# A change to a kernel

A Trainium2 kernel in raw Bass. Each change is traced through the code before it is run; then its result is given, and at the end why.

## The inputs

From the reference program:

~~~python
D_MODEL = 1024
BATCH = 1
SEQ = 512
DEPTH = 2
DA_HEADS = 8
DA_HEAD_DIM = 64
DA_WIDTH = DA_HEADS * 2 * DA_HEAD_DIM
SSD_WIDTH = D_MODEL
SSD_HEAD_DIM = 64
SSD_HEADS = SSD_WIDTH // SSD_HEAD_DIM
SSD_GROUPS = 2
SSD_STATE = 128
SSD_CONV = 4
SSD_CHUNK = 128
SSD_CONV_DIM = SSD_WIDTH + 2 * SSD_GROUPS * SSD_STATE
SW_HEADS = 16
SW_KV_HEADS = 2
SW_GQ = SW_HEADS // SW_KV_HEADS
SW_HEAD_DIM = 64
SW_WIDTH = SW_HEADS * SW_HEAD_DIM
SW_KV_WIDTH = SW_KV_HEADS * SW_HEAD_DIM
WINDOW = 128
Q_BLOCK = 128
EPS = 1e-5
N_EVEN = (DEPTH + 1) // 2
N_ODD = DEPTH // 2
EVEN_IN = 4 * DA_WIDTH + SSD_WIDTH + SSD_CONV_DIM + SSD_HEADS
EVEN_SPLITS = [DA_WIDTH, 2 * DA_WIDTH, 3 * DA_WIDTH, 4 * DA_WIDTH,
               4 * DA_WIDTH + SSD_WIDTH, 4 * DA_WIDTH + SSD_WIDTH + SSD_CONV_DIM]
ODD_IN = 2 * SW_WIDTH + 2 * SW_KV_WIDTH
ODD_SPLITS = [SW_WIDTH, SW_WIDTH + SW_KV_WIDTH, SW_WIDTH + 2 * SW_KV_WIDTH]
DEPTH_2 = 1
HEAD_DIM = 64
SB_HEADS = 4
DSA_HEADS = 4
NSA_HEADS = 4
def setup_inputs(seed=0):
    out = dict(first_inputs(seed))
    for name, value in second_inputs(seed + 1).items():
        if name != "x":
            out[name + "_2"] = value
    return out
def setup_inputs(seed=0):
    import zlib
    import numpy as np
    out = dict(_drawn_inputs(seed))
    spreads = {}
    factors = {'conv_b_a': 2.788,
     'ssd_norm_a': 3.955,
     'lambda_q1_a': 8.0,
     'lambda_k1_a': 8.0,
     'lambda_k2_a': 2.8,
     'subln_a': 6.812,
     'norm_c': 7.126,
     'b_in_c': 4.336,
     'cmp_pos_k_2': 8.0,
     'cmp_pos_v_2': 3.475,
     'norm_mem_q_2': 8.0,
     'norm_mem_kv_2': 6.816,
     'sinks_c': 4.913,
     'norm_ffn_2': 8.0}
    for name, (base, spread) in spreads.items():
        noise = np.random.default_rng([zlib.crc32(name.encode()), seed]).standard_normal(out[name].shape)
        drawn = base * np.exp(spread * noise) if base else spread * noise
        out[name] = __import__('jax').numpy.asarray(drawn.astype(out[name].dtype))
    for name, factor in factors.items():
        out[name] = (out[name] * factor).astype(out[name].dtype)
    return out
~~~

## The kernel

This version passes the check below. Parts that the changes do not touch are left out, as marked.

~~~python
import math
from contextlib import ExitStack
import concourse.bass as bass
import numpy as np
from concourse import mybir
F32 = mybir.dt.float32
F32R = mybir.dt.float32r
ALU = mybir.AluOpType
ACT = mybir.ActivationFunctionType
AXX = mybir.AxisListType.X
P = 128
D = 1024
S = 512
NT = S // P
# ... lines 15 to 23 left out
NFF = FF // P
N_CMP = 31
EPS_A = 1e-5
# ... lines 27 to 62 left out
def build(nc, w_dram, x_dram, mem_dram, const_dram, cols_dram, rows_dram, big_dram, out_dram):
    ctx = ExitStack()
    with ctx:
# ... lines 66 to 76 left out
        def sb(name, shape, line=8):
# ... lines 78 to 96 left out
        ps = ctx.enter_context(nc.psum_tensor("ps", [P, 8, 512], F32))
# ... lines 98 to 126 left out
        ss = small[:, 0:64]
        ms = small[:, 64:128]
# ... lines 129 to 140 left out
        def stream(sp, n_cut):
            end = min(cut_before[0] + n_cut + RAW, N_UNITS)
            for u in range(issued[0], end):
                if u >= RAW:
                    sp.wait_ge(lo_ready, u - RAW + 1)
                sp.dma_start(raw[:, u % RAW, :], w_dram[u]).then_inc(raw_loaded[u % RAW], 16)
            issued[0] = max(issued[0], end)
# ... lines 148 to 168 left out
                def _(sp):
                    for s in old_sems:
                        sp.sem_clear(s)
                    for p in parts:
                        p.sync(sp)
                    stream(sp, n_cut)
                    for p in parts:
                        p.store(sp)
                @block.tensor
                def _(pe):
                    for p in parts:
                        for _ in p.pe(pe) or ():
                            pass
                @block.scalar
                def _(act):
                    for p in parts:
                        for _ in p.act(act) or ():
                            pass
                @block.vector
                def _(dve):
                    for p in parts:
                        for _ in p.dve(dve) or ():
                            pass
                @block.gpsimd
                def _(pool):
                    for p in parts:
                        p.pool(pool)
            end_stage(n_cut)
        def end_stage(n_cut):
            cut_before[0] += n_cut
            first_unit[0] = cut_before[0] - 1
            for s in old_sems:
                nc.release_semaphore(s)
            old_sems.clear()
        class Part:
            cuts = 0
            def sync(self, sp):
                pass
            def store(self, sp):
                pass
            def pe(self, pe):
                pass
            def act(self, act):
                pass
            def dve(self, dve):
                pass
            def pool(self, pool):
                pass
# ... lines 217 to 220 left out
        tables_loaded = sem("tables_loaded")
# ... lines 222 to 224 left out
        class Setup(Part):
            def sync(self, sp):
                for t in range(NT):
                    sp.dma_start(x[:, t, :], x_dram[t * P:(t + 1) * P, :]).then_inc(x_tile[t], 16)
            def act(self, act):
                act.dma_start(consts[:, 0:P], const_dram[:, 0:P]).then_inc(const_loaded, 16)
                act.dma_start(cols[:, :], cols_dram).then_inc(small_loaded, 16)
                act.dma_start(rows[:, :], rows_dram.partition_broadcast(P)).then_inc(small_loaded, 16)
            def pe(self, pe):
                pe.wait_ge(const_loaded, 16)
            def dve(self, dve):
                dve.memset(neg_half, -0.5).then_inc(setup_chain, 1)
            def pool(self, pool):
                pool.wait_ge(setup_chain, 1)
        class Lambda(Part):
            def act(self, act):
                act.wait_ge(lam_dots, 2)
                act.activation(small[:, 334:336], small[:, 332:334], ACT.Exp).then_inc(lam_exps, 1)
                act.activation(small[:, 336:352], row("a_log"), ACT.Exp).then_inc(lam_exps, 1)
                act.wait_ge(tables_loaded, 16)
            def dve(self, dve):
# ... lines 246 to 256 left out
                   .then_inc(setup_chain, 1)
                dve.wait_ge(setup_chain, 4)
                dve.tensor_scalar(neg_lam, small[:, 352:353], LAMBDA_INIT, -1.0, ALU.add, ALU.mult)\
                   .then_inc(sub_ready, 1)
        class Norm(Part):
            def __init__(self, tag, src, nt, eps, gain, xs, ready=None, first=None, tables=False, after=None):
                (self.squared, self.mean, self.rooted, self.scaled, self.turned, self.out_hi, self.out_lo) = (
                    sem(tag + n) for n in ("_squared", "_mean", "_rooted", "_scaled", "_turned", "_out_hi", "_out_lo"))
# ... lines 265 to 267 left out
                self.cuts = 0 if first is None else 1
                if after:
                    after.after = self
            def act(self, act):
                for t in range(self.nt):
                    if self.ready:
                        act.wait_ge(*self.ready(t))
                    act.activation(self.xs[:, t, :], self.src[:, t, :], ACT.Square, scale=D ** -0.5,
                                   accum_out=ss[:, t:t + 1])\
                       .then_inc(self.squared, 1)
                yield
                if self.tables:
                    act.dma_start(consts[:, P:], const_dram[:, P:]).then_inc(tables_loaded, 16)
# ... lines 281 to 287 left out
            def add_eps(self, dve, t):
                dve.wait_ge(self.squared, t + 1)
                dve.tensor_scalar(ms[:, t:t + 1], ss[:, t:t + 1], self.eps, None, ALU.add).then_inc(self.mean, 1)
# ... lines 291 to 294 left out
            def beside(self, dve, t, half):
# ... lines 296 to 317 left out
            def pool(self, pool):
                for t in range(self.nt):
                    pool.wait_ge(self.mean, t + 1)
                    pool.tensor_tensor(rs[:, t:t + 1], ms[:, t:t + 1], neg_half[:, 0:1], ALU.pow)\
                        .then_inc(self.rooted, 1)
# ... lines 323 to 331 left out
        class Projection(Part):
            def __init__(self, tag, stage, jobs, outs, nt=NT, banks=(0, 1, 2, 3, 4, 5, 6, 7), norm=None, low="dve", beside=None):
                self.done, self.out_act, self.out_dve = sem(tag + "_done"), sem(tag + "_out_act"), sem(tag + "_out_dve")
# ... lines 335 to 341 left out
                self.norm, self.low, self.beside = norm, low, beside
                self.widths, self.last_unit = [], []
                u = 0
                for job in jobs:
# ... lines 346 to 348 left out
                        self.last_unit.append(u - 1)
# ... lines 350 to 355 stand in the diff
                    who = self.outs[j][0]
                    n = sum(o[0] == who for o in self.outs[:j + 1])
                    pe.wait_ge(self.out_act if who == "act" else self.out_dve, n)
            def pe(self, pe):
                u, i, n_tok = self.u0, 0, self.nt * P
                for job in self.jobs:
                    if job[0] == "F":
                        self.emptied(pe, i)
                        w = unit(pe, u)
                        for k in range(KD):
                            if self.norm and i == 0:
                                pe.wait_ge(self.norm.out_lo, k + 1)
# ... lines 368 to 373 left out
                        z.then_inc(self.done, 1)
# ... lines 375 to 381 left out
                    for k in range(KD):
                        if k % bk == 0:
                            w = unit(pe, u)
                        for t in range(self.nt):
# ... lines 386 to 390 left out
                            if k == KD - 1:
                                z.then_inc(self.done, 1)
# ... lines 393 to 442 left out
            def pool(self, pool):
                if self.low == "pool":
                    for f in range(1, self.n + 1):
                        cut_low(pool, self.u0 + f)
        class Combine(Part):
            def __init__(self, tag, stage, y, nk, x_back=0, before=None):
                self.done, self.out_dve = sem(tag + "_done"), sem(tag + "_out_dve")
                self.u0, self.y, self.nk, self.x_back, self.before = START[stage], y, nk, x_back, before
                self.cuts = nk - 1
                self.after = None
            def ready(self, t):
                return self.out_dve, 2 * t + 2
            def act(self, act):
                for k in range(1, self.nk):
                    cut_high(act, self.u0 + k)
# ... lines 458 to 493 left out
        class Turn(Part):
            def __init__(self, tag, src, dst, nk, gain=None, gate=None):
                self.turned, self.silued, self.gated, self.out_hi, self.out_lo = (
                    sem(tag + n) for n in ("_turned", "_silued", "_gated", "_out_hi", "_out_lo"))
                self.src, self.dst, self.nk, self.gate, self.silus_issued = src, dst, nk, gate, False
                self.gain = gain or (lambda k: 1.0)
            def pe(self, pe):
                for k in range(self.nk):
                    for t in range(NT):
                        last = pe.transpose(ps[:, k, t * P:(t + 1) * P], self.src(t, k), ident)
                    last.then_inc(self.turned, 1)
# ... lines 505 to 531 left out
            def pool(self, pool):
                for k in range(self.nk if self.gate else 0):
                    pool.wait_ge(self.out_hi, k + 1)
                    pool.tensor_tensor(self.dst(k)[1], self.gate(k), self.dst(k)[0].bitcast(F32),
                                       ALU.subtract).then_inc(self.out_lo, 1)
# ... lines 537 to 542 stand in the diff
            NS = 2
            NP = 4
            LAG = 3 if maps == 2 else 4
            NPT = LAG - 1
            fills = fill.n if fill else 0
            def first_turn(step):
                return min(step, n) * fill.pe_turns // n
# ... lines 550 to 559 left out
            scored, maxed, expd, mixed, turned, pT_out, valued, out_done, dve_chain, esunk, squared = (
                sem(tag + "_" + m) for m in names)
            def score(i, m):
                return ps[:, (i % NS) * maps + m, 0:units[i]["w"]]
            def prob(i, m):
                a = ((i % NP) * maps + m) * 512
                return scr[:, a:a + units[i]["w"]]
            def pT(i):
                a = (i % NPT) * 512
                return big_row[:, a:a + 512] if maps == 2 else scr[:, 2048 + a:2560 + a]
            def stat(first, i, m=None):
# ... lines 571 to 590 stand in the diff
                    for step in range(n + LAG):
                        if step < n:
                            i, u = step, units[step]
                            if i >= NS:
                                pe.wait_ge(expd if u["mask"] is None else maxed, i - NS + 1)
                            for m in range(maps):
# ... lines 597 to 600 left out
                        if 2 <= step < n + 2:
                            i, u = step - 2, units[step - 2]
                            pe.wait_ge(mixed if maps == 2 else expd, i + 1)
# ... lines 604 to 609 left out
                        if step >= LAG:
# ... lines 611 to 617 left out
                                                 u["v"][b], start=b == 0, stop=b == nb - 1)
# ... lines 619 to 626 stand in the diff
                    for step in range(n + (LAG + 2 if squares else 2)):
# ... lines 628 to 649 left out
                        if squares and step >= LAG + 2:
                            i, u = step - LAG - 2, units[step - LAG - 2]
                            act.wait_ge(out_done, i + 1)
                            if i:
                                act.wait_ge(squared, i)
                            act.activation(junk[:, :], u["out"], ACT.Square, accum_out=squares(i))\
# ... lines 656 to 663 stand in the diff
                    def beside_turns(step):
                        return (min(step + 1, n) * lead.turns // n - min(step, n) * lead.turns // n) if lead else 0
                    if lead:
                        next(beside)
# ... lines 668 to 716 left out
                    for _ in filler or ():
# ... lines 718 to 724 stand in the diff
            NP = min(4, (4096 - 2 * width) // (2 * width))
# ... lines 726 to 728 left out
            fills = fill.n if fill else 0
            def first_turn(step):
                return min(step, fill.span or n) * fill.pe_turns // (fill.span or n)
# ... lines 732 to 738 left out
                sem(tag + "_" + m) for m in names)
# ... lines 740 to 748 left out
            def stat(first, i, m=None):
# ... lines 750 to 769 stand in the diff
                    for step in range(n + LAG):
                        if step < n:
                            i, u = step, units[step]
                            if i >= NS:
                                pe.wait_ge(expd if u["mask"] is None else maxed, i - NS + 1)
# ... lines 775 to 809 left out
                        if joint:
                            for _ in range(pe_turns(step, 1)):
# ... lines 812 to 819 stand in the diff
                    for step in range(n + 2):
                        if rest and step in (3, 5):
                            rest.later_act(act, 11 + (step - 3) // 2)
                        for _ in range(turns(step)):
                            next(filler, None)
                        for g, heads_g in enumerate(groups):
# ... lines 826 to 838 left out
                            if step < n:
                                i, u = step, units[step]
                                act.wait_ge(maxed, i + 1)
                                for m in heads_g:
# ... lines 843 to 845 left out
                                    whole = u["mask"] is None
# ... lines 847 to 849 left out
                                if g == ng - 1:
# ... lines 851 to 858 stand in the diff
                    def beside_turns(step):
                        return lead.rounds(step + 1) - lead.rounds(step) if lead else 0
                    if lead:
                        next(beside)
# ... lines 863 to 866 left out
                    for step in range(n + LAG + 1):
# ... lines 868 to 904 left out
                        if fill and step == 0:
                            fill.prepare(dve)
                        for _ in range(turns(step)):
                            next(filler, None)
                        for _ in range(beside_turns(step)):
                            next(beside, None)
                    for _ in filler or ():
# ... lines 912 to 918 stand in the diff
        qT, kT, gT = part(Q, [8, S]), part(K, [8, S]), part(G, [8, S])
        v_tok, z_tok = part(V, [NT, D]), part(Z, [NT, D])
        xbc = part(XBC, [12, S])
        dt_T = small[:, 400:912]
        jobs = [("F",)] * 16 + [("T", 512, 2)] * 4 + [("F",)]
        outs = [("act" if j % 2 == 0 else "dve", "copy", qT[:, j, :], 0.125 * 2.0 ** (j + 1)) for j in range(8)]
        outs += [("act" if j % 2 == 0 else "dve", "copy", kT[:, j, :], 1.0) for j in range(8)]
        for tok, what in ((v_tok, "copy"), (z_tok, "silu")):
            for c in range(2):
                for t in range(NT):
                    who = "act" if what == "silu" or t % 2 == 0 else "dve"
# ... lines 930 to 936 stand in the diff
        fill_a = Projection("in_a2", "in_a2", [("F",)] * 12, outs, banks=(6, 7), low="pool")
        fill_g = Projection("in_a3", "in_a3", [("F",)] * 8, [("dve", "gate", gT[:, j, :], 1.0) for j in range(8)],
                            banks=(2, 3), low="pool")
        tanhed = sem("tanhed")
        units = []
        for h in range(DA_H):
            for t in range(NT):
                w = (t + 1) * P
                units.append(dict(q=[token(qT[m * 64:m * 64 + 64, h, :], t) for m in range(2)],
                                  k=[kT[m * 64:m * 64 + 64, h, 0:w] for m in range(2)], w=w,
# ... lines 947 to 953 stand in the diff
        sl_mean, sl_rooted, sl_scaled, silu_done = (
            sem(m) for m in ("sl_mean", "sl_rooted", "sl_scaled", "silu_done"))
# ... lines 956 to 958 left out
        class GateFill(Part):
            cuts = fill_g.n
# ... lines 961 to 965 left out
            def act_turn(self, act):
# ... lines 967 to 970 left out
                if j >= 0:
                    act.wait_ge(fill_g.done, j + 1)
                    act.activation(gate_a[:, j, :], fill_g.bank(j, S), ACT.Tanh, scale=0.5).then_inc(tanhed, 1)
            def dve_turn(self, dve, j):
                dve.wait_ge(tanhed, j + 1)
                dve.scalar_tensor_tensor(gate_a[:, j, :], gate_a[:, j, :], 1.0, fill_g.bank(j, S), ALU.add, ALU.mult)\
                   .then_inc(fill_g.out_dve, 1)
            started_pe, turns_act = False, 0
        gates = GateFill()
        class DtAndScale(Part):
            def pe(self, pe):
                for t in range(NT):
                    last = pe.transpose(ps[:, 7, t * 16:(t + 1) * 16], dt_T[0:16, t * P:(t + 1) * P],
                                        ident[0:16, 0:16])
                last.then_inc(dt_turned, 1)
                gates.pe_turns(pe, 8)
            def act(self, act):
# ... lines 988 to 992 left out
                gates.act_turn(act)
                for j in range(12):
                    act.activation(xbc[:, j, :], xbc[:, j, :], ACT.Silu).then_inc(silu_done, 1)
            def pool(self, pool):
                pool.wait_ge(sl_mean, 1)
                for t in range(NT):
                    pool.tensor_tensor(rs[:, t * 8:t * 8 + 8], ms[:, t * 8:t * 8 + 8], neg_half[:, 0:8], ALU.pow)\
                        .then_inc(sl_rooted, 1)
                cut_low(pool, fill_g.u0 + 1)
            def scale(self, eng, t):
                eng.wait_ge(sl_rooted, t + 1)
                ya_t = heads_a[:, t * 8:t * 8 + 8, :]
                eng.tensor_tensor(ya_t, ya_t, rs[:, t * 8:t * 8 + 8].unsqueeze(2).broadcast_to([P, 8, P]),
                                  ALU.mult).then_inc(sl_scaled, 1)
            def dve(self, dve):
                v, nabs, relu = small[:, 720:784], small[:, 784:848], small[:, 848:912]
                dve.tensor_scalar(ms[:, 0:32], ss[:, 0:32], 1.0 / P, EPS_A, ALU.mult, ALU.add).then_inc(sl_mean, 1)
                dve.wait_ge(dt_turned, 1)
                dve.tensor_tensor(v.rearrange("p (t h) -> p t h", t=NT),
                                  ps[:, 7, 0:64].rearrange("p (t h) -> p t h", t=NT),
                                  row("dt_bias").unsqueeze(1).broadcast_to([P, NT, 16]), ALU.add).then_inc(dt_chain, 1)
                dve.wait_ge(dt_chain, 1)
                dve.scalar_tensor_tensor(nabs, v, -1.0, v, ALU.mult, ALU.min).then_inc(dt_biased, 1)
                dve.tensor_scalar(relu, v, 0.0, None, ALU.max).then_inc(dt_chain, 1)
                for t in range(NT):
                    self.scale(dve, t)
                dve.wait_ge(dt_ln, 1)
                dve.wait_ge(dt_chain, 2)
# ... lines 1021 to 1035 left out
        def times_dt(eng, t, done):
            eng.tensor_tensor(xdt[:, t, :].rearrange("p (h d) -> p h d", h=SSD_H),
                              xs_tok[:, t, :].rearrange("p (h d) -> p h d", h=SSD_H),
                              dtv[:, t * 16:(t + 1) * 16].unsqueeze(2).broadcast_to([P, SSD_H, SSD_P]),
                              ALU.mult).then_inc(done, 1)
# ... lines 1041 to 1120 left out
            def pool(self, pool):
                cut_low(pool, fill_g.u0 + 2)
                pool.wait_ge(xs_out_act, 4)
                pool.wait_ge(xs_out_dve, 4)
                times_dt(pool, NT - 1, xdt_pool)
                cut_low(pool, fill_g.u0 + 3)
# ... lines 1127 to 1425 left out
            def pool(self, pool):
                for k in range(8):
                    if k == 4:
                        pool.wait_ge(gs_mean, 1)
                        pool.tensor_tensor(rs[:, 0:8], ms[:, 0:8], neg_half[:, 0:8], ALU.pow).then_inc(gs_rooted, 1)
                    pool.wait_ge(self.ya_hi_out, k + 1)
                    pool.tensor_tensor(h_lo[:, k, :], gate_a[:, k, :], h_hi[:, k, :].bitcast(F32),
                                       ALU.subtract).then_inc(self.ya_lo_out, 1)
        out_a = OutA()
        norm_c = Norm("norm_c", x, NT, EPS_A, "norm_c", part(12288, [NT, D]), out_a.ready,
                      first=START["in_c"], after=out_a)
# ... lines 1437 to 1445 left out
        jobs = [("F",)] * 10
        outs = [("dve", "bias", k_once, (col("bk"), 1.0)), ("dve", "bias", v_once, (col("bv"), 1.0))]
# ... lines 1448 to 1451 left out
        class Stacks:
# ... lines 1453 to 1455 left out
            def later_act(self, act, f):
                i = f - 2
                if i == 0 or 2 <= i < 10:
                    whole, _, hi = self.source(i)
                    act.wait_ge(in_c.out_dve, i + 1)
# ... lines 1461 to 1477 left out
            def later(self, dve, f):
                i = f - 2
                if i == 0 or 2 <= i < 10:
                    whole, lo, hi = self.source(i)
                    dve.wait_ge(c_hi, 2 if i == 0 else 2 * i)
                    for m, r in enumerate(HALVES):
                        dve.tensor_tensor(lo[r, :], whole[r, :], hi[r, m, :].bitcast(F32), ALU.subtract)\
                           .then_inc(c_lo, 1)
        stacks = Stacks()
        in_c = Projection("in_c", "in_c", jobs, outs, banks=(0, 1, 2, 3, 4, 5, 6), norm=norm_c, beside=stacks)
        class KeyCopies(Part):
            def act(self, act):
                act.wait_ge(values_turned, 1)
                act.activation(v_tok, ps[:, 7, :].rearrange("p (t d) -> p t d", t=NT), ACT.Copy)
            def pe(self, pe):
                pe.wait_ge(norm_c.out_lo, 8)
                pe.wait_ge(in_c.out_dve, 2)
                for t in range(NT):
# ... lines 1496 to 1503 stand in the diff
        units = []
        for h in range(0, SW_H, 2):
            kv = h // 8
            for t in range(NT):
                lo = max(t - 1, 0) * P
                w = (t + 1) * P - lo
                units.append(dict(q=[token(q_stack[:, h + m, :], t) for m in range(2)],
                                  halves=[half[:, kv, lo:lo + w] for half in (k_his, k_los)], w=w,
                                  ready=(queries_c, 32 * (h // 2 + 1)),
                                  mask=const("sw")[:, 2 * P - w:],
# ... lines 1514 to 1516 left out
# ... lines 1517 to 1523 stand in the diff
        out_c = Combine("out_c", "out_c", lambda k: (h_hi[:, k, :], h_lo[:, k, :]), 8, before=turn_c)
        class RowNorm(Part):
            def __init__(self, tag, eps, after, loads, store=False):
                self.squared, self.mean, self.rooted, self.scaled = (
                    sem(tag + m) for m in ("_squared", "_mean", "_rooted", "_scaled"))
                self.eps, self.storing, self.before, self.loads = eps, store, after, loads
                after.after = self
            def act(self, act):
                for t in range(NT):
                    act.wait_ge(*self.before.ready(t))
                    act.activation(scr[:, t * D:(t + 1) * D], x[:, t, :], ACT.Square, scale=D ** -0.5,
                                   accum_out=ss[:, 32 + t:33 + t])\
                       .then_inc(self.squared, 1)
            def pool(self, pool):
                for t in range(NT):
                    pool.wait_ge(self.mean, t + 1)
                    pool.tensor_tensor(rs[:, 32 + t:33 + t], ms[:, 32 + t:33 + t], neg_half[:, 0:1], ALU.pow)\
                        .then_inc(self.rooted, 1)
# ... lines 1542 to 1545 left out
            def add_eps(self, dve, t):
                dve.wait_ge(self.squared, t + 1)
                dve.tensor_scalar(ms[:, 32 + t:33 + t], ss[:, 32 + t:33 + t], self.eps, None, ALU.add)\
                   .then_inc(self.mean, 1)
            def beside(self, dve, t, half):
# ... lines 1551 to 1556 left out
            def dve(self, dve):
                self.add_eps(dve, NT - 1)
                self.scale(dve, NT - 1)
            def store(self, sp):
                if self.storing:
                    for t in range(NT):
                        sp.wait_ge(self.scaled, t + 1)
                        sp.dma_start(out_dram[t * P:(t + 1) * P, :], x[:, t, :]).then_inc(stored, 16)
                    sp.wait_ge(stored, 16 * NT)
        class TwoNorms(Norm):
            def __init__(self, tag, eps_x, eps, gain, xs, after, first):
                super().__init__(tag, x, NT, eps, gain, xs, after.ready, first=first, after=after)
                self.weighted, self.squared_x, self.eps_in, self.both, self.root_x, self.x_out = (
                    sem(tag + m) for m in ("_weighted", "_squared_x", "_eps_in", "_both", "_root_x", "_x_out"))
                self.eps_x = eps_x
# ... lines 1572 to 1590 left out
            def pool(self, pool):
                for t in range(NT):
                    pool.wait_ge(self.both, t + 1)
                    pool.tensor_tensor(rs[:, t:t + 1], ms[:, t:t + 1], neg_half[:, 0:1], ALU.pow)\
                        .then_inc(self.rooted, 1)
                pool.wait_ge(self.mean, 1)
                pool.tensor_tensor(rs[:, 32:36], ms[:, 32:36], neg_half[:, 0:4], ALU.pow).then_inc(self.root_x, 1)
# ... lines 1598 to 1650 left out
        class Mixer(Part):
# ... lines 1652 to 1739 left out
            def dve(self, dve):
                for f in range(self.n + 1):
# ... lines 1742 to 1744 left out
                    if 0 <= j < N_ROPE:
                        dve.wait_ge(self.done, j + 1)
# ... lines 1747 to 1754 left out
                    elif 0 <= j < N_FT and j % 2 == 0:
                        dve.wait_ge(self.done, j + 1)
# ... lines 1757 to 1761 left out
                for t in range(NT):
                    dve.wait_ge(self.done, N_FT + t + 1)
# ... lines 1764 to 1775 left out
        fill_m2 = Projection("in_m2", "in_m2", [("F",)] * 10,
# ... lines 1777 to 1785 left out
        sb_masks, sb_sum_of, sb_hi = (sem(m) for m in ("sb_masks", "sb_sum_of", "sb_hi"))
# ... lines 1787 to 1801 stand in the diff
                        next(filler)
# ... lines 1803 to 1836 left out
                for h in range(4):
# ... lines 1838 to 1840 left out
                    fill_unit()
# ... lines 1842 to 1849 stand in the diff
                        act.wait_ge(sb_z, 4 * h + 4)
# ... lines 1851 to 1873 left out
                for h in range(4):
# ... lines 1875 to 1878 left out
                    if h < 3:
                        exponential(h + 1)
                        logarithm(h + 1)
# ... lines 1882 to 1889 stand in the diff
                        dve.wait_ge(sb_sum, 4 * (h - 1))
# ... lines 1891 to 1909 left out
                for h in range(4):
# ... lines 1911 to 1915 left out
                    if h < 3:
# ... lines 1917 to 1923 stand in the diff
        ix_scored, ix_relu, ix_sum, ix_top, ix_sel, gate_m2 = (
            sem(m) for m in ("ix_scored", "ix_relu", "ix_sum", "ix_top", "ix_sel", "gate_m2"))
        fill_m3 = Projection("in_m3", "in_m3", [("F",)] * 14,
                             [("act", "tanh", gm[:, 10 + j, :], 0.5) for j in range(14)], banks=(6, 7), low="pool")
# ... lines 1928 to 1953 left out
        class Selection:
# ... lines 1955 to 1959 left out
            def sync(self, sp):
                sp.dma_start(mem_x, mem_dram.rearrange("(t p) d -> p t d", p=P)).then_inc(mem_loaded, 16)
                sp.dma_start(big_row[:, :], big_dram[1, :].partition_broadcast(P)).then_inc(big_loaded, 16)
            def pool(self, pool, fill):
                for f in range(1, fill.n + 1):
                    cut_low(pool, fill.u0 + f)
                    if f == 7:
                        make_blocks(pool)
# ... lines 1968 to 2026 left out
        units = []
# ... lines 2028 to 2094 left out
        class GatesThenBlocks(Part):
            n = cuts = fill_m3.n + Compression.n
            u0, blocks, rest = fill_m3.u0, Compression(), 12
# ... lines 2098 to 2100 left out
            def pe(self, pe):
                yield from fill_m3.pe(pe)
                for _ in range(self.rest):
                    yield
                yield from self.blocks.pe(pe)
            def act(self, act):
                gate_turns = fill_m3.act(act)
                for _ in range(fill_m3.n):
                    next(gate_turns)
                    yield
                for _ in gate_turns:
                    pass
                yield from self.blocks.act(act)
            def dve(self, dve):
                for _ in range(fill_m3.n):
                    yield
                yield from self.blocks.dve(dve)
        for t in range(NT):
            w = (t + 1) * P
            for h in (0, 2):
                units.append(dict(q=[token(ft[r, h // 2, :], t) for r in HALVES], k=[ft[r, 6, 0:w] for r in HALVES],
                                  w=w, mask=selected(t) if t else const("causal")[:, S - w:S], slope=[1.0, 1.0],
                                  v=[[tv[:, b, 256:320]] * 2 for b in range(t + 1)],
# ... lines 2124 to 2130 stand in the diff
            sem(m) for m in cs_names)
# ... lines 2132 to 2142 left out
        fill_kv = Projection(
            "mem_kv", "mem_kv", [("F",)] * 2 + [("T", 256, 4)],
# ... lines 2145 to 2156 stand in the diff
                        next(filler)
# ... lines 2158 to 2173 left out
                for t in range(NT):
                    last = pe.matmul(ps[:, 2 + t // 2, t % 2 * 256:(t % 2 + 1) * 256],
                                     cs_turned_p[:, t * P:(t + 1) * P], vc_diag, start=True, stop=True)
                    if t % 2:
# ... lines 2178 to 2185 stand in the diff
                act.activation(cs_flat, cs_flat, ACT.Exp).then_inc(cs_exp, 1)
                next(filler)
                for _ in norm:
                    pass
                act.wait_ge(cs_turned, 1)
# ... lines 2191 to 2201 stand in the diff
                    ins.then_inc(cs_chain, 1)
# ... lines 2203 to 2210 left out
                norm = norm_kv.dve(dve)
# ... lines 2212 to 2223 left out
                filler = fill_kv.dve(dve)
                next(filler)
                next(filler)
                for i in range(2):
                    dve.wait_ge(cs_valued, i + 1)
                    dve.tensor_tensor(o_abc[:, 2 * i:2 * i + 2, 512:768], ps[:, 2 + i, :].rearrange("p (t d) -> p t d", t=2),
# ... lines 2230 to 2236 stand in the diff
                      lambda k: (o_parts[0][:, k, :], o_parts[1][:, k, :]), 6)
# ... lines 2238 to 2241 left out
        class Up(Part):
            cuts, nk = 6, 8
# ... lines 2244 to 2318 left out
        fill_q = Projection("mem_q2", "mem_q2", [("F",)], [("dve", "copy", mem_q[:, 1, :], 0.125)], banks=(6, 7))
        fill_q.span, fill_q.starts = 3, (0, KD - 1)
        units = []
        for h in (0, 2):
            for t in range(NT):
                units.append(dict(q=[token(mem_q[r, h // 2, :], t) for r in HALVES],
                                  k=[mem_kT[r, h // 2, :] for r in HALVES], w=2 * P, mask=None,
                                  v=[[mem_v[:, b, (h + m) * 64:(h + m + 1) * 64] for m in range(2)] for b in range(2)],
# ... lines 2327 to 2333 stand in the diff
                          before=turn_m)
# ... lines 2335 to 2339 left out
        class FeedForward(Part):
            done, silu, prod, hi, lo = (sem(m) for m in ("ff_done", "ff_silu", "ff_prod", "ff_hi", "ff_lo"))
            cuts = 2 * NFF
            u0 = START["ffn_in"]
            def pe(self, pe):
                for i in range(2 * NFF):
# ... lines 2346 to 2355 left out
                    z.then_inc(self.done, 1)
            def act(self, act):
                for j in range(NFF + 1):
                    if j < NFF:
                        cut_high(act, self.u0 + 2 * j + 1)
                        act.wait_ge(self.done, 2 * j + 1)
# ... lines 2362 to 2368 left out
            def dve(self, dve):
                for j in range(NFF + 1):
                    if j < NFF:
                        cut_low(dve, self.u0 + 2 * j + 1)
                        cut_low(dve, self.u0 + 2 * j + 2)
                        dve.wait_ge(self.done, 2 * j + 2)
# ... lines 2375 to 2424 left out
    stream = []
# ... lines 2426 to 2490 left out
        [tiles(a["norm_a"][0]), tiles(a["norm_c"][0]), tiles(a["norm_mix_2"][0]), tiles(a["norm_mem_q_2"][0]),
         tiles(a["norm_mem_kv_2"][0]), tiles(a["norm_ffn_2"][0]), tiles(a["ssd_norm_a"][0]), tiles(a["subln_a"][0]),
         conv_w, tiles(a["conv_b_a"][0]), tiles(bc[0:1024]),
         tiles(bc[1024:1280]), pos,
         tiles(bc[1280:2304]), a["cmp_w2_k_2"][0], a["cmp_w2_k_2"][0], a["cmp_w2_v_2"][0]], 1))
# ... lines 2496 to 2509 left out
~~~

## The check

Each version is built for the chip and then run in the instruction-level simulator with its race detector on. The run must end, and the outputs must be finite and agree with the reference within bounds. A version can fail by a data race, a semaphore race, a deadlock, NaN or inf, wrong values, a read of memory that it has not written, or a refusal by the build. The simulator fills memory that was never written with NaN and refuses most reads of bytes that still belong to an earlier tile.

## Change 1, to the kernel above

~~~diff
--- before.py
+++ after.py
@@ -350,6 +350,11 @@
                 assert u == self.n and len(self.widths) == len(outs), (tag, u, self.n)
             def bank(self, i, n):
                 return ps[:, self.banks[i % len(self.banks)], 0:n]
+            def all_read(self, pe):
+                for who, done in (("act", self.out_act), ("dve", self.out_dve)):
+                    n = sum(o[0] == who for o in self.outs)
+                    if n:
+                        pe.wait_ge(done, n)
             def emptied(self, pe, i):
                 j = i - len(self.banks)
                 if j >= 0:
@@ -537,6 +542,11 @@
             def wait_bank(self, pe, b):
                 if b < self.nk:
                     pe.wait_ge(self.gated if self.gate else self.out_lo, b + 1)
+        class Emptied(Part):
+            def __init__(self, projection):
+                self.projection = projection
+            def pe(self, pe):
+                self.projection.all_read(pe)
         def attend(tag, units, maps=1, fill=None, squares=None, lead=None):
             n = len(units)
             t_bank, nb_t, o_bank, nb_o = (2, 2, 4, 2) if maps == 1 else (4, 1, 5, 1)
@@ -571,20 +581,17 @@
                 a = first + (2 * (i % 4) if maps == 2 else i % 8)
                 return small[:, a:a + maps] if m is None else small[:, a + m:a + m + 1]
             NMAX, DEN, RDEN, ESINK, RATIO = 300, 308, 316, 324, 354
-            with nc.Block() as block:
-                @block.sync
-                def _(sp):
+            class Attention(Part):
+                cuts = fills
+                def sync(self, sp):
                     if lead:
                         lead.sync(sp)
-                    stream(sp, fills)
-                @block.gpsimd
-                def _(pool):
+                def pool(self, pool):
                     if lead:
                         lead.pool(pool, fill)
                     elif fill:
                         fill.pool(pool)
-                @block.tensor
-                def _(pe):
+                def pe(self, pe):
                     filler = fill.pe(pe) if fill else None
                     if lead:
                         lead.pe(pe, filler)
@@ -619,8 +626,7 @@
                             last.then_inc(valued, 1)
                     for _ in filler or ():
                         pass
-                @block.scalar
-                def _(act):
+                def act(self, act):
                     filler = fill.act(act) if fill else None
                     if lead:
                         lead.act(act, filler)
@@ -656,8 +662,7 @@
                                .then_inc(squared, 1)
                     for _ in filler or ():
                         pass
-                @block.vector
-                def _(dve):
+                def dve(self, dve):
                     links = [0]
                     filler = fill.dve(dve) if fill else None
                     beside = lead.dve(dve, filler) if lead else None
@@ -718,7 +723,7 @@
                         pass
                     for _ in beside or ():
                         pass
-            end_stage(fills)
+            return Attention()
         def attend_pairs(tag, units, width, fill=None, lead=None, rest=None):
             n = len(units)
             NS, LAG = 2, 3
@@ -750,20 +755,17 @@
                 a = first + 2 * (i % 4)
                 return small[:, a:a + 2] if m is None else small[:, a + m:a + m + 1]
             NMAX, DEN, RDEN, ESINK = 300, 308, 316, 324
-            with nc.Block() as block:
-                @block.sync
-                def _(sp):
+            class Pairs(Part):
+                cuts = fills
+                def sync(self, sp):
                     if lead:
                         lead.sync(sp)
-                    stream(sp, fills)
-                @block.gpsimd
-                def _(pool):
+                def pool(self, pool):
                     if lead:
                         lead.pool(pool, fill)
                     elif fill:
                         fill.pool(pool)
-                @block.tensor
-                def _(pe):
+                def pe(self, pe):
                     filler = fill.pe(pe) if fill else None
                     if lead:
                         lead.pe(pe, filler)
@@ -812,8 +814,7 @@
                                 next(filler, None)
                     for _ in filler or ():
                         pass
-                @block.scalar
-                def _(act):
+                def act(self, act):
                     filler = fill.act(act) if fill else None
                     if lead:
                         lead.act(act, filler)
@@ -851,8 +852,7 @@
                                     last.then_inc(expd, 1)
                     for _ in filler or ():
                         pass
-                @block.vector
-                def _(dve):
+                def dve(self, dve):
                     links = [0]
                     filler = fill.dve(dve) if fill else None
                     beside = lead.dve(dve, filler) if lead else None
@@ -912,7 +912,7 @@
                         pass
                     for _ in beside or ():
                         pass
-            end_stage(fills)
+            return Pairs()
         def token(ap, t):
             return ap[:, t * P:(t + 1) * P]
         Q, K, V, G, Z, XBC = 0, 4096, 8192, 12288, 16384, 20480
@@ -930,7 +930,7 @@
                     outs.append((who, what, tok[:, t, c * 512:(c + 1) * 512], 1.0))
         outs += [("dve", "copy", dt_T[:, :], 1.0)]
         norm_a = Norm("norm_a", x, NT, EPS_A, "norm_a", part(G, [NT, D]), lambda t: (x_tile[t], 16), first=0, tables=True)
-        run(Setup(), norm_a, Projection("in_a", "in_a", jobs, outs, norm=norm_a), Lambda())
+        first_projection = Projection("in_a", "in_a", jobs, outs, norm=norm_a)
         y_a = x
         conv_chain = sem("conv_chain")
         outs = [("dve", "conv", xbc[:, j, :], (4 * j, j, conv_chain)) for j in range(12)]
@@ -947,7 +947,7 @@
                                   mask=const("alibi")[:, S - w:S], slope=2.0 ** -(h + 1),
                                   v=[v_tok[:, b, h * P:(h + 1) * P] for b in range(t + 1)], dv=P,
                                   out=y_a[:, t, h * P:(h + 1) * P]))
-        attend("da", units, maps=2, fill=fill_a, squares=lambda i: ss[:, i % NT * 8 + i // NT:i % NT * 8 + i // NT + 1])
+        first_attention = attend("da", units, maps=2, fill=fill_a, squares=lambda i: ss[:, i % NT * 8 + i // NT:i % NT * 8 + i // NT + 1])
         dta = small[:, 400:464]
         dtv = small[:, 464:528]
         decays = small[:, 528:720]
@@ -1496,8 +1496,6 @@
                     last = pe.transpose(ps[:, 7, t * P:(t + 1) * P], v_once[:, t * P:(t + 1) * P], ident)
                 last.then_inc(values_turned, 1)
                 pe.wait_ge(keys_c, 96)
-        run(gates, DtAndScale(), TokenMajor(), Chunks(), out_a, norm_c,
-            in_c, KeyCopies())
         fill_c = Projection("in_c2", "in_c2", [("F",)] * 8,
                             [("dve", "bias", gT[:, j, :], (col("bg", j), 1.0)) for j in range(8)],
                             banks=(6, 7), low="pool")
@@ -1517,7 +1515,9 @@
                                   sink=[row("sinks")[:, h + m:h + m + 1] for m in range(2)],
                                   neg_sink=[neg_sink[:, h + m:h + m + 1] for m in range(2)]))
         fill_c.span = len(units) + 2
-        attend_pairs("sw", units, 2 * P, fill=fill_c, rest=stacks)
+        run(Setup(), norm_a, first_projection, Lambda(), Emptied(first_projection), first_attention, gates, DtAndScale(), TokenMajor(), Chunks(), out_a, norm_c,
+            in_c, KeyCopies(),
+            attend_pairs("sw", units, 2 * P, fill=fill_c, rest=stacks))
         recycle()
         turn_c = Turn("oc", lambda t, k: o_tok[:, t, k * P:(k + 1) * P], lambda k: (h_hi[:, k, :], h_lo[:, k, :]), 8,
                       gate=lambda k: gT[:, k, :])
@@ -1787,15 +1787,11 @@
         def spl(half, h, b, first):
             a = tri_at[b] + first * P - b * P
             return half[:, h % 2, a:tri_at[b] + S - b * P]
-        with nc.Block() as block:
-            @block.sync
-            def _(sp):
-                stream(sp, fill_m2.n)
-            @block.gpsimd
-            def _(pool):
+        class StickBreaking(Part):
+            cuts = fill_m2.n
+            def pool(self, pool):
                 fill_m2.pool(pool)
-            @block.tensor
-            def _(pe):
+            def pe(self, pe):
                 filler = fill_m2.pe(pe)
                 def fill_unit():
                     for _ in range(KD):
@@ -1842,8 +1838,7 @@
                     values(h)
                     if h < 3:
                         fill_unit()
-            @block.scalar
-            def _(act):
+            def act(self, act):
                 filler = fill_m2.act(act)
                 def magnitude(h):
                     for b in range(NT):
@@ -1882,8 +1877,7 @@
                         next(filler)
                 for _ in filler:
                     pass
-            @block.vector
-            def _(dve):
+            def dve(self, dve):
                 filler = fill_m2.dve(dve)
                 def softplus(h):
                     if h >= 2:
@@ -1917,7 +1911,7 @@
                         softplus(h + 1)
                 for _ in filler:
                     pass
-        end_stage(fill_m2.n)
+        run(StickBreaking())
         sel = arena[:, 25088:26624]
         sel_at = (None, 0, 256, 640)
         relu_at = ((), (0, 256, 512, 768), (1024, 1408, 1792, 2176), (2560, 3072, 3584, 0))
@@ -2124,7 +2118,7 @@
                                   out=o_abc[:, t, 256 + h * 64:256 + (h + 2) * 64]))
                 if t:
                     units[-1]["mask_ready"] = (ix_sel, t)
-        attend_pairs("swa", units, S, fill=GatesThenBlocks(), lead=Selection())
+        run(attend_pairs("swa", units, S, fill=GatesThenBlocks(), lead=Selection()))
         cs_names = ["cs_scored", "cs_chain", "cs_shifted", "cs_exp", "cs_prob", "cs_turned", "cs_pT", "cs_valued",
                     "cs_out"]
         cs_scored, cs_chain, cs_shifted, cs_exp, cs_prob, cs_turned, cs_pT, cs_valued, cs_out = (
@@ -2145,12 +2139,9 @@
             [("act", "copy", mem_kT[:, 0, :], 1.0), ("dve", "copy", mem_kT[:, 1, :], 1.0),
              ("act", "copy", mem_v[:, 0, :], 1.0), ("dve", "copy", mem_v[:, 1, :], 1.0)], nt=2, banks=(0, 1, 5, 6),
             norm=norm_kv)
-        with nc.Block() as block:
-            @block.sync
-            def _(sp):
-                stream(sp, fill_kv.n)
-            @block.tensor
-            def _(pe):
+        class CompressedKeys(Part):
+            cuts = fill_kv.n
+            def pe(self, pe):
                 filler = fill_kv.pe(pe)
                 def fill_unit():
                     for _ in range(KD):
@@ -2178,8 +2169,7 @@
                         last.then_inc(cs_valued, 1)
                 for _ in filler:
                     pass
-            @block.scalar
-            def _(act):
+            def act(self, act):
                 norm, filler = norm_kv.act(act), fill_kv.act(act)
                 next(norm)
                 act.wait_ge(cs_shifted, 1)
@@ -2191,11 +2181,9 @@
                 act.activation(cs_turned_p, ps[:, 4, :], ACT.Copy).then_inc(cs_pT, 1)
                 for _ in filler:
                     pass
-            @block.gpsimd
-            def _(pool):
+            def pool(self, pool):
                 norm_kv.pool(pool)
-            @block.vector
-            def _(dve):
+            def dve(self, dve):
                 links = [0]
                 def link(ins):
                     links[0] += 1
@@ -2230,7 +2218,7 @@
                                       o_abc[:, 2 * i:2 * i + 2, 512:768], ALU.add).then_inc(cs_out, 1)
                 for _ in filler:
                     pass
-        end_stage(fill_kv.n)
+        run(CompressedKeys())
         o_parts = halves("o_abc", ARENA, ARENA + 3072, 6)
         recycle()
         turn_o = Turn("om", lambda t, k: o_abc[:, t, k * P:(k + 1) * P],
@@ -2327,7 +2315,7 @@
                                   out=o_mem[:, t, h * 64:(h + 2) * 64]))
                 if h:
                     units[-1]["ready"] = (fill_q.out_dve, 1)
-        attend_pairs("mem", units, 2 * P, fill=fill_q)
+        run(attend_pairs("mem", units, 2 * P, fill=fill_q))
         turn_m = Turn("omem", lambda t, k: o_mem[:, t, k * P:(k + 1) * P],
                       lambda k: (om_parts[0][:, k, :], om_parts[1][:, k, :]), 2)
         mem_out = Combine("mem_out", "mem_out", lambda k: (om_parts[0][:, k, :], om_parts[1][:, k, :]), 2,
~~~

### Trace

**Step 1. The hunks, in order.**
1. `Projection.all_read`: PE waits for the full counts of `out_act` and `out_dve`.
2. New part `Emptied`: calls `all_read` on PE only.
3. `attend`: its own `nc.Block()` becomes class `Attention`, with `cuts = fills` and methods `sync/pool/pe/act/dve`. `stream` and `end_stage` move to `run`. Banks 0-7, `scr`, `ss`, `small`.
4. `attend_pairs`: the same, as class `Pairs`.
5. `run(Setup(), norm_a, Projection..., Lambda())` is removed and the projection is named `first_projection`.
6. The "da" attention is stored as `first_attention`.
7. `run(gates, DtAndScale(), ... KeyCopies())` is removed.
8. One `run` now holds Setup through the "sw" pairs, with `Emptied(first_projection)` before `first_attention`.
9. `StickBreaking`, "swa", `CompressedKeys` and "mem" become parts, each run alone.

**Step 2. Names and class bodies.** `cuts = fills` sits in a class body inside a function, and `fills` is a local of that function, assigned above it. `Part` is defined before `Emptied`, `Attention` and `Pairs`. `run` iterates `p.pe(pe) or ()`. The printed bodies contain `next(filler)` and no `yield` of their own, so they run when called and return None. The `Attention` object is built early but emits instructions only in `run`, after `gates` and `DtAndScale` exist. Closes on `return Attention()`.

**Step 3. Hunk 9, parts run alone.** Each of these was one block followed by `end_stage`, and `run` gives one block, `stream(sp, n_cut)` and `end_stage(n_cut)`. The addition is `for s in old_sems: sp.sem_clear(s)`. `end_stage` does `old_sems.clear()`, so after an earlier `run` the list is empty unless `recycle()` ran in between. No printed `recycle()` lies directly before these four parts. No fault is shown here.

**Step 4. What the large merge removes.** Three block boundaries go: in_a to "da", "da" to gates/`DtAndScale`, and `KeyCopies` to "sw". Every cross-engine dependence over them now needs a semaphore wait. Engines are independent and synchronise only through semaphores, as the Trainium skill says in its architecture overview.

**Step 5. Boundary in_a to "da".** Does PE score before `qT`, `kT` and `v_tok` are evacuated? `Emptied.pe` waits for all `out_act` and `out_dve`, and it precedes attention on PE. Banks 0-7 of the projection are then read as well. The attention writes `y_a = x`. `norm_a` read `x` before its scaled and transposed values reached PE, so a DVE write of `out` after `valued` follows those reads. For this boundary `Emptied` closes the PSUM and operand question.

**Step 6. Boundary "da" to gates, PSUM.** With maps=2 the scores use banks `(i % 2) * 2 + m`, that is 0 to 3. `fill_g` uses banks 2 and 3. PE at step 33 waits `mixed` for 32, and the mix consumes the exponentials of unit 31, which follow DVE's reads of its scores (banks 2 and 3), so those reads precede the first gate matmul.

Bank 7 is different. `fill_a` alternates banks 6 and 7, so unit 11 lands in 7 and DVE reads it as "conv". `DtAndScale.pe` then starts with `pe.transpose(ps[:, 7, ...])` and prints no wait. No `Emptied(fill_a)` was added. Whether DVE's turn for unit 11 lies before the `mixed` or other signal that PE waits on is decided in left-out lines, so this place stays a possible fault only.

**Step 7. Boundary "da" to `DtAndScale`, the sums of squares.** The passed callback is `squares=lambda i: ss[:, i % NT * 8 + i // NT : ...+1]`. There are 8 heads times 4 tiles, so n = 32. Unit 0 writes column 0, unit 1 column 8, unit 16 column 4, and unit 31 column 3*8+7 = 31. The writer is ACT:

`act.wait_ge(out_done, i + 1)`, then `act.wait_ge(squared, i)`, then `act.activation(junk[:, :], u["out"], ACT.Square, accum_out=squares(i))`, with `.then_inc(squared, 1)`.

With LAG = 3 the ACT loop runs steps 0 to 36, and unit 31 is squared at step 36, after `out_done` reaches 32.

The reader is the first line of `DtAndScale.dve`:

`dve.tensor_scalar(ms[:, 0:32], ss[:, 0:32], 1.0 / P, EPS_A, ALU.mult, ALU.add).then_inc(sl_mean, 1)`

It reads all 32 columns and no wait stands before it. Formerly the end of the attention block separated the two.

**Step 8. Does anything else order that read after the last Square?** `squared` is a local of `attend`, so neither `gates` nor `DtAndScale` can name it. `Emptied` waits on PE, and only for `first_projection`. The printed end of `Attention.dve` is `for _ in filler or (): pass` and `for _ in beside or (): pass`. `beside` is None, because "da" has no `lead`.

Could the filler tail wait for something ACT issues after unit 31's Square? `fill_a`'s outputs are all on DVE and wait for `fill_a.done`. `first_turn(step)` reaches `fill.pe_turns` at step 32, so PE finishes the fill by about step 31. Its last value matmul is at step 34. `out_done` 32 needs `valued` 32, which follows the whole fill on PE's in-order matmul stream. So every `fill_a.done` precedes the condition that releases Square 31, and it cannot signal that the Square has ended.

Could DVE's loop body (left out) wait for `squared`? Whether it does is not printed. The last Square, however, is released by `out_done` 32, the final product of that loop, and nothing later in the loop needs the sum. The printed uses of `squared` are ACT's own wait and increment.

So after `out_done` 32, ACT reads `u["out"]` into `junk` and writes column 31, while DVE has nothing printed to stop it from reading columns 0 to 31. Earlier columns may also be behind, since the ACT loop lags the DVE loop. The accesses meet on `ss` with no ordering semaphore.

**Step 9. Consequences of the same race.** `ss` columns above 3 have no printed writer before these Squares, because `norm_a` used `ss[:, t:t+1]` for t = 0 to 3. If DVE runs ahead, it would read column 31 before its only visible writer. Through `ms`, `rs` and `self.scale(dve, t)` that would scale the heads by a bad value. DVE and Pool scaling could also rewrite `y_a` while Square 31 reads it.

**Step 10. Other places.** ACT's Silu on `xbc` needs DVE's convolutions. The lines before it (988 to 992) are left out; if they wait for `dt_biased`, DVE's queue order covers the matter. `KeyCopies` to "sw": PE waits `keys_c` 96 in `KeyCopies`, and units carry `ready=(queries_c, ...)`. ACT's copy into `v_tok` has no printed increment, so PE's use of those values depends on lines not printed; ACT's program order puts the copy ahead of its later exponentials, which PE awaits.

**Step 11. Weighing.** The unordered pair ACT `accum_out=squares(31)` against DVE `ss[:, 0:32]` follows from printed lines on every schedule, early in the run. Bank 7 is a second, possible one. A stale or never-written read is the same fault seen by value, and the race detector is expected to report the unordered pair. The forecast is a data race.

Verdict before the run: it fails with a data race (chance of passing: 5 in 100).

### Result

The version failed with a data race.

~~~text
RaceCondition: Single-core race (core 0)
READ(consts_59) without proper synchronization with prior op WRITE(consts_59) that updates tables_loaded to 16, but this READ only waited on tables_loaded >= 0. The prior op is SDMA packets on HWDGE queue of Activation (qActDynamicHW) engines 0,1,2,3,4,5,6,7,8,9,10,11,12,13,14,15 (#3 on engine 0).
Prior Instruction I-3890 : ACT DMACopy out=[dt.float32@consts_59_set+128:[[3592, 128], [1, 3464]]] in=[dt.float32@tables_set+128:[[3592, 128], [1, 3464]]] queue=qActDynamicHW mode=Copy oob_is_err=True cce_op=AluOpType.bypass single_packet=False ant_dge_precooked=True  update:S[tables_loaded]+=16
Current Instruction I-5208 : DVE TENSOR_TENSOR_REDUCE_ADD_MIN wait:S[da_scored]>=1 out=[dt.float32@scr_57_set:[[4096, 128], [1, 128]], dt.float32@small_62_set+300:[[936, 128], [1, 1]]] in=[dt.float32@ps_set:[[4096, 128], [1, 128]], dt.float32@consts_59_set+1408:[[3592, 128], [1, 128]], 300000000000000000000000000000000000000, -0.5] isa_opcode=174 verify=True op_name=TENSOR_TENSOR_REDUCE_ADD_MIN rd1_en=True subdim=0 shape=CustomDveShape.TTSS imm2=0.0 row=1 perf_max=0 stateful=False 
~~~

## Trying a fix

The message pairs the ACT DMA that fills `consts[:, P:]`, for which `tables_loaded` goes to 16, with a DVE mask reduction that waits only for `da_scored` 1 and has seen `tables_loaded` at 0. `Norm.act` issues the load and only `Lambda.act` waits for it. DVE takes `const("alibi")` in the first unit; the block end removed by the merged `run` line used to cover that. `Emptied` waits for projection outputs, not for the tables. DVE must wait for 16 itself; `Lambda` is the last table-related part before attention, and PE and Pool get the same wait there. The other lost boundaries are mended too: step 7's sums on `ss`, step 6's bank 7, the last attention outputs, `in_c` results left in banks 0 to 2 before the "sw" scores, and the ACT copy into `v_tok`, which signals nobody.

~~~diff
--- before.py
+++ after.py
@@ -238,4 +238,8 @@
                 pool.wait_ge(setup_chain, 1)
         class Lambda(Part):
+            def pe(self, pe):
+                pe.wait_ge(tables_loaded, 16)
+            def pool(self, pool):
+                pool.wait_ge(tables_loaded, 16)
             def act(self, act):
                 act.wait_ge(lam_dots, 2)
@@ -256,4 +260,5 @@
                 dve.tensor_tensor(small[:, 352:353], small[:, 334:335], small[:, 335:336], ALU.subtract)\
                    .then_inc(setup_chain, 1)
+                dve.wait_ge(tables_loaded, 16)
                 dve.wait_ge(setup_chain, 4)
                 dve.tensor_scalar(neg_lam, small[:, 352:353], LAMBDA_INIT, -1.0, ALU.add, ALU.mult)\
@@ -584,4 +589,5 @@
             class Attention(Part):
                 cuts = fills
+                summed = (squared, n)
                 def sync(self, sp):
                     if lead:
@@ -980,4 +986,5 @@
         class DtAndScale(Part):
             def pe(self, pe):
+                pe.wait_ge(*first_attention.summed)
                 for t in range(NT):
                     last = pe.transpose(ps[:, 7, t * 16:(t + 1) * 16], dt_T[0:16, t * P:(t + 1) * P],
@@ -1007,4 +1014,5 @@
             def dve(self, dve):
                 v, nabs, relu = small[:, 720:784], small[:, 784:848], small[:, 848:912]
+                dve.wait_ge(*first_attention.summed)
                 dve.tensor_scalar(ms[:, 0:32], ss[:, 0:32], 1.0 / P, EPS_A, ALU.mult, ALU.add).then_inc(sl_mean, 1)
                 dve.wait_ge(dt_turned, 1)
@@ -1487,7 +1495,8 @@
         in_c = Projection("in_c", "in_c", jobs, outs, banks=(0, 1, 2, 3, 4, 5, 6), norm=norm_c, beside=stacks)
         class KeyCopies(Part):
+            copied = sem("values_copied")
             def act(self, act):
                 act.wait_ge(values_turned, 1)
-                act.activation(v_tok, ps[:, 7, :].rearrange("p (t d) -> p t d", t=NT), ACT.Copy)
+                act.activation(v_tok, ps[:, 7, :].rearrange("p (t d) -> p t d", t=NT), ACT.Copy).then_inc(self.copied, 1)
             def pe(self, pe):
                 pe.wait_ge(norm_c.out_lo, 8)
@@ -1497,4 +1506,5 @@
                 last.then_inc(values_turned, 1)
                 pe.wait_ge(keys_c, 96)
+                pe.wait_ge(self.copied, 1)
         fill_c = Projection("in_c2", "in_c2", [("F",)] * 8,
                             [("dve", "bias", gT[:, j, :], (col("bg", j), 1.0)) for j in range(8)],
@@ -1516,6 +1526,7 @@
                                   neg_sink=[neg_sink[:, h + m:h + m + 1] for m in range(2)]))
         fill_c.span = len(units) + 2
-        run(Setup(), norm_a, first_projection, Lambda(), Emptied(first_projection), first_attention, gates, DtAndScale(), TokenMajor(), Chunks(), out_a, norm_c,
-            in_c, KeyCopies(),
+        run(Setup(), norm_a, first_projection, Lambda(), Emptied(first_projection), first_attention, Emptied(fill_a),
+            gates, DtAndScale(), TokenMajor(), Chunks(), out_a, norm_c,
+            in_c, KeyCopies(), Emptied(in_c),
             attend_pairs("sw", units, 2 * P, fill=fill_c, rest=stacks))
         recycle()
~~~

DVE now sees `tables_loaded` at 16 before any mask read, and the load does not depend on anything after that wait. The added PE waits count work that the earlier blocks finished without later parts, so a deadlock is unlikely, and one more semaphore should fit. The larger risk is a further crossing hidden in left-out lines: shared arena bytes, weight cuts passing from DVE to Pool, or SBUF regions reused between the merged stages. Chance of passing: 42 in 100.

The patched version passed the check.

The run bears out waiting for the tables as the cure of the reported race; it was not run on a chip. "DVE must wait for 16 itself" is too strict: the new wait in `Lambda.pe` stands before PE's first score, so DVE's wait for `da_scored` already follows it. The run does not separate the two waits. The patch adds more order than that race needs: no printed line of PE or Pool reads the tables, and PE gives up overlap with the last Squares. No run tested the hunks for `ss`, bank 7, banks 0 to 2 and `v_tok` alone, and the need for each of them rests partly on left-out lines.

## Why change 1 failed

Before the change, the first `run` ended its block after `Lambda()`, so DVE could not reach attention until ACT had passed its wait for the tables. ACT's wait binds ACT alone. The `out_act` counts behind `Emptied` come from ACT work queued before `Lambda.act`, so they carry no knowledge of the load.

The rule comes from the message and from the Trainium skill's DMA page: data has landed once the full increment has arrived. A chip therefore has the same missing order, though a load issued this early may well have landed by then; no run showed wrong values from it.

The trace in hindsight. The outcome was reached by a cause that the message does not report: steps 7 and 8 chose `ss`, while the reported pair is the table load and DVE's mask read.

Step 5, "closes the PSUM and operand question", is false: `all_read` waits on PE only for `out_act` and `out_dve`, not `tables_loaded`, and the mask is a DVE operand. Step 9, "DVE and Pool scaling", is false as to Pool: `DtAndScale.pool` only takes powers and calls `cut_low`. Step 11's "follows from printed lines on every schedule" claims more than step 8, which left DVE's loop body open. The mask, which the trace never considered, is read in the first unit, before DVE comes to `ss`.

Step 6 rested on left-out lines, as did steps 8 and 10 partly. The results settle neither `ss` nor bank 7: the first run stopped before either, and the patched version guards both, with `summed` and `Emptied(fill_a)`.

To carry over. When blocks are merged, take each load or other write in the earlier block, list which engines wait for its semaphore, and check every other engine that touches those bytes in the later part. For a load such as the table load here, such an engine is covered by its own wait for the full count, or by a wait for a signal that another engine gives after it has waited for that count.
